# GLA intra-chunk scores: 64×64 diagonal blocks gathered in a compact buffer and placed into `scores` at the end, with new masks, matmul blocks and milestones

A Trainium2 kernel in raw Bass, reviewed for correctness before it was run.

## The reference

~~~python
import math
import numpy as np
import jax
import jax.numpy as jnp
from jax import lax
D_MODEL = 1024
BATCH = 1
SEQ = 256
DEPTH = 2
DEC_BATCH = 1
DEC_SEQ = 64
PAST_LEN = 256
CHUNK = 64
Q_BLOCK = 128
EPS = 1e-6
NEG_INF = -1e30
H_A = 4
DK_A = 32
DV_A = 64
GLA_RANK = 16
GLA_TAU = 16.0
H_D = 4
DK_D = 64
DV_D = 128
H_R = 4
DK_R = 64
DV_R = 64
ROPE_BASE = 10000.0
D_FF = 2816
W_GLA = H_A * DV_A
W_DIFF = H_D * DV_D
W_RET = H_R * DV_R
D_MIX = W_GLA + W_DIFF + W_RET
IN_SPLITS = (GLA_RANK, H_A * DK_A, H_A * DK_A, W_GLA, W_GLA,
             2 * H_D * DK_D, 2 * H_D * DK_D, W_DIFF,
             H_R * DK_R, H_R * DK_R, W_RET, W_RET)
D_IN = 3344
kernel_name = 'hymba_gla_diff_retention_macaron_step'
def _rms_norm(x, g):
    xf = x.astype(jnp.float32)
    y = xf * lax.rsqrt(jnp.mean(xf * xf, axis=-1, keepdims=True) + EPS)
    return (y * g.astype(jnp.float32)).astype(x.dtype)
def _layer_norm(x, g):
    xf = x.astype(jnp.float32)
    xc = xf - jnp.mean(xf, axis=-1, keepdims=True)
    y = xc * lax.rsqrt(jnp.mean(xc * xc, axis=-1, keepdims=True) + EPS)
    return (y * g.astype(jnp.float32)).astype(x.dtype)
def _swiglu(h, w_up, w_down):
    gate, up = jnp.split(h @ w_up, 2, axis=-1)
    return (jax.nn.silu(gate) * up) @ w_down
def _to_chunks(x, c):
    b, t, h, d = x.shape
    return x.reshape(b, t // c, c, h, d).transpose(1, 0, 3, 2, 4)
def _from_chunks(o):
    n, b, h, c, d = o.shape
    return o.transpose(1, 0, 3, 2, 4).reshape(b, n * c, h, d)
def _rotary(x, pos):
    half = x.shape[-1] // 2
    inv = ROPE_BASE ** (-jnp.arange(half, dtype=jnp.float32) / half)
    ang = pos.astype(jnp.float32)[:, None] * inv[None, :]
    cos = jnp.cos(ang)[None, :, None, :]
    sin = jnp.sin(ang)[None, :, None, :]
    xf = x.astype(jnp.float32)
    x1, x2 = xf[..., :half], xf[..., half:]
    return jnp.concatenate([x1 * cos - x2 * sin, x1 * sin + x2 * cos], axis=-1).astype(x.dtype)
def _gla_chunked(q, k, v, log_a, s0):
    t = q.shape[1]
    c = min(CHUNK, t)
    tri = jnp.tril(jnp.ones((c, c), dtype=bool))
    def step(s, inp):
        qc, kc, vc, ac = inp
        b = jnp.cumsum(ac, axis=2)
        rel = jnp.where(tri[:, :, None], b[:, :, :, None, :] - b[:, :, None, :, :], -jnp.inf)
        scores = jnp.einsum('bhtsd,bhsd->bhts', qc[:, :, :, None, :] * jnp.exp(rel), kc)
        o = jnp.einsum('bhts,bhsv->bhtv', scores, vc) + jnp.einsum('bhtd,bhdv->bhtv', qc * jnp.exp(b), s)
        b_last = b[:, :, -1]
        s_new = jnp.exp(b_last)[..., None] * s + jnp.einsum(
            'bhsd,bhsv->bhdv', kc * jnp.exp(b_last[:, :, None, :] - b), vc)
        return s_new, o
    xs = tuple(_to_chunks(a.astype(jnp.float32), c) for a in (q, k, v, log_a))
    s_fin, o = lax.scan(step, s0.astype(jnp.float32), xs)
    return _from_chunks(o), s_fin.astype(s0.dtype)
def _retention_chunked(q, k, v, s0):
    t = q.shape[1]
    c = min(CHUNK, t)
    lg = jnp.log(1.0 - 2.0 ** (-5.0 - jnp.arange(H_R, dtype=jnp.float32)))
    idx = jnp.arange(c, dtype=jnp.float32)
    tri = idx[:, None] >= idx[None, :]
    dec = jnp.exp(jnp.where(tri[None], (idx[:, None] - idx[None, :])[None] * lg[:, None, None], -jnp.inf))
    q_dec = jnp.exp((idx[None, :] + 1.0) * lg[:, None])
    k_dec = jnp.exp((c - 1.0 - idx[None, :]) * lg[:, None])
    c_dec = jnp.exp(c * lg)
    def step(s, inp):
        qc, kc, vc = inp
        scores = jnp.einsum('bhtd,bhsd->bhts', qc, kc) * dec[None]
        o = jnp.einsum('bhts,bhsv->bhtv', scores, vc) + jnp.einsum(
            'bhtd,bhdv->bhtv', qc * q_dec[None, :, :, None], s)
        s_new = c_dec[None, :, None, None] * s + jnp.einsum(
            'bhsd,bhsv->bhdv', kc * k_dec[None, :, :, None], vc)
        return s_new, o
    xs = tuple(_to_chunks(a.astype(jnp.float32), c) for a in (q, k, v))
    s_fin, o = lax.scan(step, s0.astype(jnp.float32), xs)
    return _from_chunks(o), s_fin.astype(s0.dtype)
def _diff_attention(q, k, v, q_pos, k_pos, lam):
    b, tq = q.shape[0], q.shape[1]
    qb = min(Q_BLOCK, tq)
    nb = tq // qb
    kf = k.astype(jnp.float32) * DK_D ** -0.5
    vf = v.astype(jnp.float32)
    slopes = 2.0 ** (-8.0 * jnp.arange(1, H_D + 1, dtype=jnp.float32) / H_D)
    k_chunk = k_pos // CHUNK
    q_blocks = q.astype(jnp.float32).reshape(b, nb, qb, H_D, 2, DK_D).swapaxes(0, 1)
    p_blocks = q_pos.reshape(nb, qb)
    def one_block(args):
        qblk, pblk = args
        s = jnp.einsum('bqhmd,bkhmd->bmhqk', qblk, kf)
        dist = jnp.abs(pblk[:, None] - k_pos[None, :]).astype(jnp.float32)
        visible = k_chunk[None, :] <= (pblk // CHUNK)[:, None]
        s = jnp.where(visible, s - slopes[:, None, None] * dist, NEG_INF)
        p = jax.nn.softmax(s, axis=-1)
        a = p[:, 0] - lam * p[:, 1]
        return jnp.einsum('bhqk,bkhv->bqhv', a, vf)
    o = lax.map(one_block, (q_blocks, p_blocks))
    return o.swapaxes(0, 1).reshape(b, tq, H_D, DV_D)
def _mixer(h, l, P, past_k, past_v, s_gla0, s_ret0):
    b, t, _ = h.shape
    past_len = 0 if past_k is None else past_k.shape[1]
    pos = past_len + jnp.arange(t)
    z = h @ P['w_in'][l]
    offs = [int(o) for o in np.cumsum(IN_SPLITS)[:-1]]
    a_lr, gq, gk, gv, gr, dq, dk, dv, rq, rk, rv, rg = jnp.split(z, offs, axis=-1)
    q_a = gq.reshape(b, t, H_A, DK_A) * DK_A ** -0.5
    k_a = gk.reshape(b, t, H_A, DK_A)
    v_a = gv.reshape(b, t, H_A, DV_A)
    log_a = jax.nn.log_sigmoid((a_lr @ P['w_gla_a2'][l] + P['b_gla_a'][l]).astype(jnp.float32)) / GLA_TAU
    o_a, s_gla = _gla_chunked(q_a, k_a, v_a, log_a.reshape(b, t, H_A, DK_A), s_gla0)
    o_a = _rms_norm(o_a.astype(h.dtype), P['gla_norm'][l]).reshape(b, t, W_GLA) * jax.nn.silu(gr)
    q_d = dq.reshape(b, t, H_D, 2, DK_D)
    k_rows = dk.reshape(b, t, H_D, 2 * DK_D)
    v_rows = dv.reshape(b, t, H_D, DV_D)
    if past_k is None:
        k_all, v_all = k_rows, v_rows
    else:
        k_all = jnp.concatenate([past_k.astype(k_rows.dtype), k_rows], axis=1)
        v_all = jnp.concatenate([past_v.astype(v_rows.dtype), v_rows], axis=1)
    lam_p = P['diff_lambda'][l].astype(jnp.float32)
    lam_init = 0.8 - 0.6 * math.exp(-0.3 * l)
    lam = jnp.exp(jnp.sum(lam_p[0] * lam_p[1])) - jnp.exp(jnp.sum(lam_p[2] * lam_p[3])) + lam_init
    o_d = _diff_attention(q_d, k_all.reshape(b, past_len + t, H_D, 2, DK_D), v_all,
                          pos, jnp.arange(past_len + t), lam)
    o_d = (_rms_norm(o_d.astype(h.dtype), P['diff_subln'][l]) * (1.0 - lam_init)).reshape(b, t, W_DIFF)
    q_r = _rotary(rq.reshape(b, t, H_R, DK_R), pos)
    k_r = _rotary(rk.reshape(b, t, H_R, DK_R), pos) * DK_R ** -0.5
    v_r = rv.reshape(b, t, H_R, DV_R)
    o_r, s_ret = _retention_chunked(q_r, k_r, v_r, s_ret0)
    o_r = _layer_norm(o_r.astype(h.dtype), P['ret_norm'][l]).reshape(b, t, W_RET) * jax.nn.silu(rg)
    out = jnp.concatenate([o_a, o_d, o_r], axis=-1) @ P['w_out'][l]
    return out, k_rows, v_rows, s_gla, s_ret
def _layer(x, l, P, past_k, past_v, s_gla0, s_ret0):
    h = _rms_norm(x, P['ffn1_norm_pre'][l])
    x = x + 0.5 * _rms_norm(_swiglu(h, P['ffn1_w_up'][l], P['ffn1_w_down'][l]), P['ffn1_norm_post'][l])
    h = _rms_norm(x, P['mix_norm_pre'][l])
    m, k_rows, v_rows, s_gla, s_ret = _mixer(h, l, P, past_k, past_v, s_gla0, s_ret0)
    x = x + _rms_norm(m, P['mix_norm_post'][l])
    h = _rms_norm(x, P['ffn2_norm_pre'][l])
    x = x + 0.5 * _rms_norm(_swiglu(h, P['ffn2_w_up'][l], P['ffn2_w_down'][l]), P['ffn2_norm_post'][l])
    return x, k_rows, v_rows, s_gla, s_ret
def setup_inputs(seed: int = 0) -> dict:
    key = jax.random.key(seed)
    ks = jax.random.split(key, 24)
    f32 = jnp.float32
    def nrm(k, shape, scale):
        return jax.random.normal(k, shape, f32) * scale
    def gain(k, shape):
        return 1.0 + 0.05 * jax.random.normal(k, shape, f32)
    return {
        'x_prompt': nrm(ks[0], (BATCH, SEQ, D_MODEL), 1.0),
        'x_sample': nrm(ks[1], (DEC_BATCH, DEC_SEQ, D_MODEL), 1.0),
        'cache_diff_k': nrm(ks[2], (DEPTH, DEC_BATCH, PAST_LEN, H_D, 2 * DK_D), 1.0),
        'cache_diff_v': nrm(ks[3], (DEPTH, DEC_BATCH, PAST_LEN, H_D, DV_D), 1.0),
        'state_gla': nrm(ks[4], (DEPTH, DEC_BATCH, H_A, DK_A, DV_A), 1.0),
        'state_ret': nrm(ks[5], (DEPTH, DEC_BATCH, H_R, DK_R, DV_R), 1.0),
        'ffn1_norm_pre': gain(ks[6], (DEPTH, D_MODEL)),
        'ffn1_w_up': nrm(ks[7], (DEPTH, D_MODEL, 2 * D_FF), D_MODEL ** -0.5),
        'ffn1_w_down': nrm(ks[8], (DEPTH, D_FF, D_MODEL), D_FF ** -0.5),
        'ffn1_norm_post': gain(ks[9], (DEPTH, D_MODEL)),
        'mix_norm_pre': gain(ks[10], (DEPTH, D_MODEL)),
        'w_in': nrm(ks[11], (DEPTH, D_MODEL, D_IN), D_MODEL ** -0.5),
        'w_gla_a2': nrm(ks[12], (DEPTH, GLA_RANK, H_A * DK_A), GLA_RANK ** -0.5),
        'b_gla_a': nrm(ks[13], (DEPTH, H_A * DK_A), 0.1),
        'gla_norm': gain(ks[14], (DEPTH, H_A, DV_A)),
        'diff_lambda': nrm(ks[15], (DEPTH, 4, DK_D), 0.1),
        'diff_subln': gain(ks[16], (DEPTH, DV_D)),
        'ret_norm': gain(ks[17], (DEPTH, H_R, DV_R)),
        'w_out': nrm(ks[18], (DEPTH, D_MIX, D_MODEL), D_MIX ** -0.5),
        'mix_norm_post': gain(ks[19], (DEPTH, D_MODEL)),
        'ffn2_norm_pre': gain(ks[20], (DEPTH, D_MODEL)),
        'ffn2_w_up': nrm(ks[21], (DEPTH, D_MODEL, 2 * D_FF), D_MODEL ** -0.5),
        'ffn2_w_down': nrm(ks[22], (DEPTH, D_FF, D_MODEL), D_FF ** -0.5),
        'ffn2_norm_post': gain(ks[23], (DEPTH, D_MODEL)),
    }
def reference(x_prompt, x_sample, cache_diff_k, cache_diff_v, state_gla, state_ret,
              ffn1_norm_pre, ffn1_w_up, ffn1_w_down, ffn1_norm_post,
              mix_norm_pre, w_in, w_gla_a2, b_gla_a, gla_norm, diff_lambda, diff_subln,
              ret_norm, w_out, mix_norm_post,
              ffn2_norm_pre, ffn2_w_up, ffn2_w_down, ffn2_norm_post):
    P = {
        'ffn1_norm_pre': ffn1_norm_pre, 'ffn1_w_up': ffn1_w_up, 'ffn1_w_down': ffn1_w_down,
        'ffn1_norm_post': ffn1_norm_post, 'mix_norm_pre': mix_norm_pre, 'w_in': w_in,
        'w_gla_a2': w_gla_a2, 'b_gla_a': b_gla_a, 'gla_norm': gla_norm, 'diff_lambda': diff_lambda,
        'diff_subln': diff_subln, 'ret_norm': ret_norm, 'w_out': w_out, 'mix_norm_post': mix_norm_post,
        'ffn2_norm_pre': ffn2_norm_pre, 'ffn2_w_up': ffn2_w_up, 'ffn2_w_down': ffn2_w_down,
        'ffn2_norm_post': ffn2_norm_post,
    }
    bp = x_prompt.shape[0]
    xp, xs = x_prompt, x_sample
    kp, vp, gp, rp = [], [], [], []
    ksm, vsm, gsm, rsm = [], [], [], []
    for l in range(DEPTH):
        xp, k_, v_, g_, r_ = _layer(xp, l, P, None, None,
                                    jnp.zeros((bp, H_A, DK_A, DV_A), x_prompt.dtype),
                                    jnp.zeros((bp, H_R, DK_R, DV_R), x_prompt.dtype))
        kp.append(k_); vp.append(v_); gp.append(g_); rp.append(r_)
        xs, k_, v_, g_, r_ = _layer(xs, l, P, cache_diff_k[l], cache_diff_v[l], state_gla[l], state_ret[l])
        ksm.append(k_); vsm.append(v_); gsm.append(g_); rsm.append(r_)
    new_k_prompt = jnp.stack(kp)
    new_v_prompt = jnp.stack(vp)
    state_gla_prompt = jnp.stack(gp)
    state_ret_prompt = jnp.stack(rp)
    new_k_sample = jnp.stack(ksm)
    new_v_sample = jnp.stack(vsm)
    state_gla_sample = jnp.stack(gsm)
    state_ret_sample = jnp.stack(rsm)
    return (xp, xs, new_k_prompt, new_v_prompt, state_gla_prompt, state_ret_prompt,
            new_k_sample, new_v_sample, state_gla_sample, state_ret_sample)
_drawn_inputs = setup_inputs
def setup_inputs(seed=0):
    import zlib
    import numpy as np
    out = dict(_drawn_inputs(seed))
    spreads = {}
    factors = {'diff_lambda': 3.473}
    for name, (base, spread) in spreads.items():
        noise = np.random.default_rng([zlib.crc32(name.encode()), seed]).standard_normal(out[name].shape)
        drawn = base * np.exp(spread * noise) if base else spread * noise
        out[name] = jnp.asarray(drawn.astype(out[name].dtype))
    for name, factor in factors.items():
        out[name] = (out[name] * factor).astype(out[name].dtype)
    return out
~~~

## The kernel before

This version passed the check below.

Parts that the change does not touch are left out, as marked.

~~~python
from contextlib import ExitStack
import numpy as np
import concourse.bass as bass
from concourse import mybir
F32 = mybir.dt.float32
F32R = mybir.dt.float32r
U8 = mybir.dt.uint8
ACT = mybir.ActivationFunctionType
ALU = mybir.AluOpType
AX = mybir.AxisListType
P = 128
DEPTH, D, D_FF, D_IN = 2, 1024, 2816, 3344
T_P, T_S, PAST = 256, 64, 256
T = T_P + T_S
KD = D // P
KF = D_FF // P
TOK = (0, 128, 192)
EPS = 1e-6
RANK, H, DK_A, DV_A, DK_D, DV_D, DK_R, DV_R = 16, 4, 32, 64, 64, 128, 64, 64
C_BIAS, C_GLA, C_ATT, C_RET, C_LAM, C_ATT1, C_MAPS = 0, 1, 3, 4, 6, 7, 8
PARAMS = 6 * KD + 9
ROW_B = 6 * 2 * KD
ROW_GLA, ROW_ATT, ROW_RET = ROW_B + 2, ROW_B + 6, ROW_B + 8
ROWS = ROW_B + 12
THIRD = ((0, 8), (8, 15), (15, 22))
N_UP, N_DOWN, N_MIX, N_OUT = 2 * KF, 3 * KD, 27, KD
U_F1, U_MIX = 0, N_UP + N_DOWN
U_OUT = U_MIX + N_MIX
U_F2 = U_OUT + N_OUT
UNITS = U_F2 + N_UP + N_DOWN
SLOTS = 6
X_IN_BANK = (4, 5, 7)
X_BANK, Y_BANK = (0, 1, 4, 5, 7, 6), (0, 1, 4, 5, 7, 2)
G_F1, G_MIX = 0, KF + KD
G_OUT = G_MIX + N_MIX
G_F2 = G_OUT + N_OUT
GROUPS = G_F2 + KF + KD
GQ, GK, GV, RQ, RK, RV, GR, RG = 0, 1, 2, 4, 6, 8, 22, 24
DQ, DKK, DV = (10, 13, 16, 19), (11, 14, 17, 20), (12, 15, 18, 21)
NZ = 26
W_IN_TILE = (0, 1, 2, 3, 18, 19, 20, 21, 22, 23, 6, 10, 14, 7, 11, 15, 8, 12, 16, 9, 13, 17, 4, 5, 24, 25)
HEAD_AT = ((0, 2, "head64"), (2, 2, "head64"), (8, 1, "head128"), (9, 1, "head128"), (10, 1, "head128"), (11, 1, "head128"),
           (4, 2, "head64"), (6, 2, "head64"))
HEAD_ORDER = (2, 3, 4, 0, 1, 6, 7, 5)
STAT_HEADS = {"a": (0, 1, 6, 7, 2, 3, 4), "b": (5,)}
STAT_COLS = {"a": (0, 11), "b": (11, 12)}
STAT_BANK = {"a": 3, "b": 6}
LEVELS = (128, 64, 32, 16, 8, 4, 2, 1, 0)
SPLITS = DKK + DV + (GV, GV + 1, RV, RV + 1)
ATT = [(h, b) for h in range(H) for b in range(3)]
KEYS = (1, 2, 3)
BIAS_AT = (0, 128, 384)
OPENING = 4
PIECES = 8
G_BANK = tuple(v if v < OPENING + 2 else (v - OPENING - 2) % 3 for v in range(N_MIX))
G_PRIOR = tuple(max([w for w in range(v) if G_BANK[w] == G_BANK[v]], default=None) for v in range(N_MIX))
# ... lines 57 to 60 left out
SCHEDULE = (
# ... lines 62 to 86 left out
def milestones():
    pe, act, dve, pool = [], [], [], []
    for kind, *arg in SCHEDULE:
# ... lines 90 to 100 left out
            pool += ["dist0", "dist1"]
        elif kind == "weight":
            act.append(f"weight{n}")
            pool.append(f"qk{n}")
            if n < 6:
                pool.append(f"dist{n + 2}")
        elif kind == "level":
            pe.append(f"level{n}")
            dve.append(f"score{n}")
        elif kind == "gla_keys":
            act += ["from_start", "to_end"]
            dve += ["q_start", "k_end"]
        elif kind == "ketok":
            pe.append("ketok")
            act.append("ketok")
        elif kind in ("gla_state", "ret_state"):
            pe.append(kind)
            dve.append(kind)
        elif kind in ("gla_o", "rot", "ret_s", "ret_o"):
# ... lines 120 to 151 left out
MILESTONES = milestones()
READER = {"tok": ("act", "tok"), "rot": ("dve", "rot"), "ret_kt": ("act", "ret_kt"), "ketok": ("act", "ketok"), "ret_s": ("dve", "ret_s"),
          "ret_state": ("dve", "ret_state"), "ret_o": ("dve", "ret_o"), "ret_mu": ("dve", "ret_xc")}
SHARED = [(kind, "" if not arg else arg[0]) for kind, *arg in SCHEDULE if kind in READER]
def constants():
# ... lines 157 to 165 left out
    add("lam", np.tile(np.concatenate([lam, 1.0 - lam])[None, :], (P, 1)))
# ... lines 167 to 178 left out
    add("cos", np.cos(ang.astype(np.float32)))
    add("sin", np.sin(ang.astype(np.float32)))
    lg = np.log(1.0 - 2.0 ** (-5.0 - np.arange(H)))
    loc = np.concatenate([np.arange(T_P), np.arange(T_S)])
    last = np.concatenate([np.full(T_P, T_P - 1), np.full(T_S, T_S - 1)])
    for j in range(2):
        add(f"k_dec{j}", np.exp((last - loc)[None, :] * lg[2 * j + r // 64][:, None]))
    for j in range(2):
        add(f"q_dec{j}", np.exp((np.arange(T_S) + 1.0)[None, :] * lg[2 * j + r // 64][:, None]))
    for h in range(H):
        dt = r[None, :] - r[:, None]
        diag = np.where(dt >= 0, np.exp(np.maximum(dt, 0) * lg[h]), 0.0)
        samp = np.where((r[:, None] >= 64) & (r[None, :] >= 64), diag, 0.0)
        add(f"dec{h}", np.concatenate([diag, samp, diag, np.exp((dt + 128) * lg[h])], axis=1))
    def bias(qp, kp):
        return np.where(kp[None, :] // 64 <= qp[:, None] // 64, -np.abs(qp[:, None] - kp[None, :]), -1e30)
    b2 = bias(PAST + r % 64, np.concatenate([np.arange(PAST), PAST - 64 + r]))
    b2[:, PAST:PAST + 64] = -1e30
    add("bias", np.concatenate([bias(r, r), bias(128 + r, np.arange(256)), b2], axis=1))
    masks = []
    for c in LEVELS[1:]:
        if c:
            m = (r[:, None] // (2 * c) == r[None, :] // (2 * c)) & (r[:, None] % (2 * c) < c) & (r[None, :] % (2 * c) >= c)
        else:
            m = r[:, None] == r[None, :]
        s = m & (r[:, None] >= 64) & (r[None, :] >= 64)
        masks.append(np.concatenate([m, s, m], axis=1))
    return np.concatenate(parts, axis=1), at, np.concatenate(masks, axis=1).astype(np.uint8)
def build(nc, ins, outs, table_at):
    ctx = ExitStack()
    with ctx:
        def sb(name, shape, dt=F32):
            return ctx.enter_context(nc.sbuf_tensor(name, shape, dt))
        def sem(name):
            return ctx.enter_context(nc.semaphore(name))
        raw0 = (nc.sbuf_base + 31) // 32 * 32
        raw = [sb(f"raw{s}", [P, KD * P]) for s in range(SLOTS)]
        w_h = [sb(f"w_h{s}", [P, KD * P], F32R) for s in range(SLOTS)]
        w_l = [nc.alloc_sbuf_tensor_at(f"w_l{s}", [P, KD * P], F32R, offset=raw0 + s * 4 * KD * P) for s in range(SLOTS)]
        x = sb("x", [P, KD, T])
        y = sb("y", [P, KD, T])
        NCONST = sum(n for _, n in table_at.values())
        FIRST = table_at["rot"][0]
        N_PAR = 16 * 10
        const = sb("const", [P, NCONST])
        mask = sb("mask", [P, 8, 3 * P], U8)
        par = sb("par", [P, DEPTH, PARAMS])
        a2 = sb("a2", [RANK, DEPTH, P])
        lam_e = sb("lam_e", [P, DEPTH * 2])
        gains = [par[:, l, 0:6 * KD].rearrange("p (a k) -> p a k", a=6) for l in range(DEPTH)]
        smalls = [par[:, l, 6 * KD:PARAMS] for l in range(DEPTH)]
        rs = sb("rs", [P, T])
        var = sb("var", [P, 4])
        inv = sb("inv", [P, 4])
        ssum = sb("ssum", [P, T])
        ssum_x = sb("ssum_x", [P, T])
        sq_2 = sb("sq_2", [P, 2 * T])
        sq = [sq_2[:, 0:T], sq_2[:, T:2 * T]]
        base = nc.sbuf_base
        def placer(start):
            here = [start]
            def place(name, shape, dt=F32):
                size = (1 if dt == U8 else 4) * int(np.prod(shape[1:]))
                t = nc.alloc_sbuf_tensor_at(name, shape, dt, offset=here[0])
                here[0] += (size + 31) // 32 * 32
# ... lines 244 to 266 left out
        assert 4 * P * H <= (NZ - DQ[3]) * T and 2 * KD <= DQ[2]
        rv_tok = place("rv_tok", [P, 3, 256])
        rk_tok = place("rk_tok", [P, 3, 256])
        dk_tok = place("dk_tok", [P, 3, H, P])
        dv_tok = place("dv_tok", [P, 3, H, P])
        gv_tok = place("gv_tok", [P, 3, 256])
        gk_tok = place("gk_tok", [P, 3, P])
        scores = place("scores", [P, H, 4, P])
        probs = place("probs", [P, 2, 4 * P])
        probs_t = place("probs_t", [P, 3, P])
        kc_t = place("kc_t", [P, H, PAST])
        vc = place("vc", [P, 2, H * P])
        decay = place("decay", [P, T])
        wgt_0 = place("wgt_0", [P, T])
        qk_0 = place("qk_0", [P, 2, T])
        alr = ssum_x
        wgt = [wgt_0, ssum]
        qk_w = [qk_0, sq_2[:, :].rearrange("p (a t) -> p a t", a=2)]
        s0_a = place("s0_a", [P, DV_A])
# ... lines 286 to 295 left out
        ps = ctx.enter_context(nc.psum_tensor("ps", [P, 8, 512], F32))
        ps_g, ps_m = ps[:, 0:4, :], ps[:, 4:8, :]
        ps_stat, ps_rs = ps[:, 6, :], ps[:, 7, :]
        x_out = const[:, table_at["cos"][0]:table_at["cos"][0] + 3 * D].rearrange("p (i c) -> p i c", i=3)
        def half(i, hf):
            return i, slice(hf * 512, hf * 512 + 512)
        def slot(l, u):
# ... lines 303 to 345 left out
        def after(e, l, who, name):
            e.wait_ge(mix[who], l * len(MILESTONES[who]) + place_of[who][name])
        def then_pass(e):
            e.sem_inc(passed, 1)
        block = ctx.enter_context(nc.Block())
        rearr = lambda t: t[:, :, :].rearrange("p a b -> p (a b)")
        @block.sync
        def _(sp):
            def load(l, u, s, src, k):
                sp.wait_ge(w_used, l * UNITS + u + 1)
                sp.dma_start(raw[s][:, 0:k * P].rearrange("p (k c) -> p k c", k=k), src).then_inc(raw_in[s], 16)
            def columns(w, l, c, r0=0, r1=D):
# ... lines 358 to 362 left out
            def ffn(l, u0, w_up, w_down):
# ... lines 364 to 367 left out
                with sp.Fori(0, KD // 2) as i:
                    for b in range(2):
                        for t, (a, z_) in enumerate(THIRD):
                            u = u0 + N_UP + 3 * b + t
                            load(l, 6 * i + u, slot(l, u), columns(w_down, l, bass.ds(2 * P * i + b * P, P), a * P, z_ * P), z_ - a)
            sp.dma_start(x_in[:, 0:2, :], ins["x_prompt"][0].rearrange("(i p) c -> p i c", p=P)).then_inc(x_loaded, 16)
            sp.dma_start(x_in[0:64, 2, :], ins["x_prompt"][0, TOK[2]:T_P, :]).then_inc(x_loaded, 16)
            sp.dma_start(x_in[64:128, 2, :], ins["x_sample"][0]).then_inc(x_loaded, 16)
            for l in range(DEPTH):
                ffn(l, U_F1, ins["ffn1_w_up"], ins["ffn1_w_down"])
# ... lines 378 to 398 left out
        def hi(act, l, u, i=0):
            if u >= UNITS:
                l, u = l + 1, u - UNITS
            if l < DEPTH:
                s, cols = slot(l, u), blocks_of(u) * P
                act.wait_ge(raw_in[s], 16 * i + landed(l, u))
                act.activation(w_h[s][:, 0:cols], raw[s][:, 0:cols], ACT.Copy).then_inc(w_hi, 1)
        def lo(dve, l, u, i=0):
            if u >= UNITS:
# ... lines 408 to 413 left out
        def _(pool):
# ... lines 415 to 435 left out
            def qk(l, n):
                cols = slice(0, T_P if LEVELS[n] >= 64 else T)
                after(pool, l, "act", f"weight{n}")
                if n >= 2:
                    after(pool, l, "pe", f"level{n - 2}")
                w = wgt[n % 2][:, cols].rearrange("p (o t) -> p o t", o=1)
                mark("pool", pool.tensor_tensor(qk_w[n % 2][:, :, cols], z[:, GQ:GQ + 2, cols], w.broadcast_to([P, 2, w.shape[2]]),
                                                ALU.mult), f"qk{n}")
            for v in range(2):
                lo(pool, 0, v)
            for l in range(DEPTH):
                sum_x(l, 0)
                if l == 0:
                    for i in range(PIECES):
                        pool.wait_ge(w_used, SLOTS + 8 + 5 * i)
                        a, b = FIRST + i * (NCONST - FIRST) // PIECES, FIRST + (i + 1) * (NCONST - FIRST) // PIECES
                        pool.dma_start(const[:, a:b], ins["tables"][:, a:b]).then_inc(tables_loaded, 16)
                    for i in range(2):
                        pool.wait_ge(w_used, SLOTS + 8 + 5 * (PIECES + i))
                        pool.dma_start(mask[:, 4 * i:4 * i + 4, :].rearrange("p a b -> p (a b)"),
                                       ins["masks"][:, 12 * P * i:12 * P * (i + 1)]).then_inc(masks_loaded, 16)
                pool.wait_ge(w_used, SLOTS + l * UNITS + U_MIX)
                then_pass(pool)
                pool.dma_start(kc_raw, ins["cache_diff_k"][bass.ds(l, 1), 0].rearrange("a (i p) h d -> p (a i) (h d)", p=P)
                               ).then_inc(past_in, 16)
                pool.dma_start(vc[:, :, :], ins["cache_diff_v"][bass.ds(l, 1), 0].rearrange("a (i p) h d -> p (a i) (h d)", p=P)
                               ).then_inc(past_in, 16)
                pool.dma_start(s0_a[:, :], ins["state_gla"][bass.ds(l, 1), 0].rearrange("a h d v -> (a h d) v")
                               ).then_inc(past_in, 16)
                pool.dma_start(s0_r[:, :, :], ins["state_ret"][bass.ds(l, 1), 0].rearrange("a (j h) d v -> (a h d) j v", j=2)
                               ).then_inc(past_in, 16)
                add_y(l, 0)
                sum_x(l, 1)
                for kind, *arg in SCHEDULE:
                    n = arg[0] if arg else None
                    if kind == "logit":
                        dist(l, 0)
                        dist(l, 1)
                    elif kind == "past" and n == 1:
                        after(pool, l, "pe", "kct1")
                        then_pass(pool)
                        pool.memset(scores[:, :, :, :], 0.0).then_inc(mem_set, 1)
                    elif kind == "weight":
                        qk(l, n)
                        if n < 6:
                            dist(l, n + 2)
                    elif kind == "gla_state":
                        after(pool, l, "dve", "gla_state")
                        then_pass(pool)
                        for i, name in enumerate(("prompt", "sample")):
                            pool.dma_start(outs[f"state_gla_{name}"][bass.ds(l, 1), 0].rearrange("a h d v -> (a h d) v"),
                                           st_a[:, i, :]).then_inc(st_stored, 16)
                    elif kind == "tok" and n == 7:
                        after(pool, l, "act", "tok7")
                        then_pass(pool)
                        for t, name in ((dk_tok, "k"), (dv_tok, "v")):
                            o = outs[f"new_{name}_prompt"]
# ... lines 493 to 514 left out
        def _(pe):
# ... lines 516 to 521 left out
            def tile_part(s, bank, k0, k1, order=range(KD), xh=xn_h, xl=xn_l):
# ... lines 523 to 525 left out
                if k1 == KD:
                    mm.then_inc(w_used, 1)
            def opening_step(l, u0, n, i, order=range(KD), xh=xn_h, xl=xn_l):
                pe.wait_ge(xn_lo, (l * 4 + n) * KD + i + 1)
# ... lines 530 to 568 left out
            def ffn(l, u0, g0, norm, n, m):
# ... lines 570 to 581 left out
                def down_pair(i):
                    for b in range(2):
                        pe.wait_ge(evac, 2 * i + (l * GROUPS + g0 + KF + b - 1))
                        for t, (a, z_) in enumerate(THIRD):
# ... lines 586 to 588 left out
                            for k in range(a, z_):
                                mm = product(ps[:, 2 + b, 0:T], slot(l, u), k - a, hid_h[:, k, :], hid_l[:, k, :], k == 0, k == KF - 1)
                            mm.then_inc(w_used, 1)
                with pe.Fori(0, KD // 2 - 1) as i:
                    down_pair(i)
# ... lines 594 to 626 left out
            half_rows = lambda h: slice(64 * (h % 2), 64 * (h % 2) + 64)
            def heads_out(bank, j, sc, v_tok, s0, q0):
                pair = (2 * j, 2 * j + 1)
                out = lambda h: ps[half_rows(h), bank, :]
# ... lines 631 to 648 left out
            def mixer_step(l, kind, n):
# ... lines 650 to 661 left out
                elif kind == "tok":
                    pe.wait_ge(evac, l * GROUPS + G_MIX + SPLITS[n] + 2)
                    shared_free(l, kind, n)
                    for i in range(3):
                        mm = pe.transpose(bank3[:, i * P:(i + 1) * P], z[:, SPLITS[n], TOK[i]:TOK[i] + P], C("ident"))
                    mark("pe", mm, f"tok{n}")
                elif kind == "level":
                    if n < 8:
                        after(pe, l, "pool", f"qk{n}")
                    if n:
                        after(pe, l, "dve", f"score{n - 1}")
                    else:
                        after(pe, l, "act", "kct1")
                        after(pe, l, "dve", "minus")
                    qs, ks = (z[:, GQ, :], z[:, GK, :]) if n == 8 else (qk_w[n % 2][:, 0, :], qk_w[n % 2][:, 1, :])
                    todo = [(3, 0, 1)] if n == 0 else [(0, 1, 1), (2, 0, 0)] if n == 1 else [(0, 1, 1), (1, 2, 2), (2, 0, 0)]
                    for at, si, ti in todo:
                        for h in range(H):
                            r = slice(h * 32, h * 32 + 32)
                            mm = pe.matmul(ps_m[:, h, at * P:(at + 1) * P], ks[r, TOK[si]:TOK[si] + P],
                                           qs[r, TOK[ti]:TOK[ti] + P], start=True, stop=True)
                    mark("pe", mm, f"level{n}")
                elif kind == "ketok":
                    after(pe, l, "dve", "k_end")
                    shared_free(l, kind)
                    for i in range(3):
                        mm = pe.transpose(bank3[:, i * P:(i + 1) * P], qk_w[0][:, 1, TOK[i]:TOK[i] + P], C("ident"))
                    mark("pe", mm, "ketok")
                elif kind == "gla_state":
                    after(pe, l, "act", "ketok")
                    after(pe, l, "dve", "score8")
                    for i in range(2):
                        pe.matmul(ps[:, 4, 0:256], gk_tok[:, i, :], gv_tok[:, i, :], start=i == 0, stop=i == 1)
                    mark("pe", pe.matmul(ps[:, 4, 256:512], gk_tok[64:128, 2, :], gv_tok[64:128, 2, :], start=True, stop=True,
                                         skip_group_check=True), "gla_state")
                elif kind == "gla_o":
                    after(pe, l, "dve", "score8")
                    after(pe, l, "act", "tok9")
                    rows = lambda h: slice(h * 32, h * 32 + 32)
                    mark("pe", heads_out(5 + n, n, scores, gv_tok, lambda h: s0_a[rows(h), :], lambda h: q_s[rows(h), :]), f"gla_o{n}")
                elif kind == "rot":
                    pe.wait_ge(evac, l * GROUPS + G_MIX + RQ + n + 2)
                    shared_free(l, kind, n)
                    mark("pe", pe.matmul(bank3[:, 0:T], C("rot"), z[:, RQ + n, :], start=True, stop=True), f"rot{n}")
                elif kind == "ret_s":
                    after(pe, l, "dve", "rot3")
                    after(pe, l, "dve", f"ret_s{n - 1}" if n else "score8")
                    shared_free(l, kind, n)
                    q, k = z[:, RQ + n, :], z[:, RK + n, :]
                    for at, w, si, ti, st in ((256, 256, 0, 0, True), (0, 128, P, P, False), (128, 128, TOK[2], TOK[2], False)):
                        for hh, bank in ((0, 3), (1, 7)):
                            r = half_rows(hh)
                            mm = pe.matmul(ps[:, bank, at:at + w], k[r, si:si + P], q[r, ti:ti + w], start=st, stop=at == 128,
                                           skip_group_check=True)
                    mark("pe", mm, f"ret_s{n}")
                elif kind == "ret_kt":
# ... lines 718 to 806 left out
            for l in range(DEPTH):
                ffn(l, U_F1, G_F1, 0, 0, 0)
                opening(l, U_MIX, 1, 2, 1)
                pe.wait_ge(tables_loaded, PIECES * 16)
                for kind, *arg in SCHEDULE:
                    if kind == "part":
# ... lines 813 to 830 left out
        def _(act):
            act.dma_start(const[:, 0:FIRST], ins["tables"][:, 0:FIRST]).then_inc(x_loaded, 16)
            norms = ("ffn1_norm_pre", "ffn1_norm_post", "mix_norm_pre", "mix_norm_post", "ffn2_norm_pre", "ffn2_norm_post")
            for n, name in enumerate(norms):
                r = n * DEPTH * KD
                act.dma_start(par_in[r:r + DEPTH * KD, :], ins[name].rearrange("l (k p) -> (l k) p", p=P)).then_inc(par_loaded, 16)
            act.dma_start(par_in[ROW_B:ROW_B + DEPTH, :], ins["b_gla_a"]).then_inc(par_loaded, 16)
            act.dma_start(par_in[ROW_GLA:ROW_GLA + 2 * DEPTH, :], ins["gla_norm"].rearrange("l (j h) v -> (l j) (h v)", j=2)
                          ).then_inc(par_loaded, 16)
            act.dma_start(par_in[ROW_ATT:ROW_ATT + DEPTH, :], ins["diff_subln"]).then_inc(par_loaded, 16)
            act.dma_start(par_in[ROW_RET:ROW_RET + 2 * DEPTH, :], ins["ret_norm"].rearrange("l (j h) v -> (l j) (h v)", j=2)
                          ).then_inc(par_loaded, 16)
            act.dma_start(a2[:, :, :], ins["w_gla_a2"].rearrange("l r c -> r l c")).then_inc(lam_loaded, 16)
            act.dma_start(lam_in[:, :, :, :].rearrange("p l a b -> p (l a b)"),
                          ins["diff_lambda"].rearrange("(o l) a b -> o (l a b)", o=1).broadcast_to([P, DEPTH * 4 * DK_D])
                          ).then_inc(lam_loaded, 16)
            def tile(t, k):
                return t[:, k, :] if isinstance(k, int) else t[:, bass.ds(k, 1), :].rearrange("p a t -> p (a t)")
            def split_hi(l, n, k, src, gain):
                scale = 1.0 if gain is None else gains[l][:, gain, k:k + 1]
                dst = xw_h if gain is None else xn_h
                act.activation(dst[:, k, :], src[:, k, :], ACT.Copy, scale=scale).then_inc(xn_hi, 1)
            def root(l, n, half=False):
                act.wait_ge(ss_mm, l * 6 + n + 1)
                act.activation(var[:, 0:3], ps_stat[:, 0:3], ACT.Sqrt, scale=(4.0 if half else 1.0) / D).then_inc(ss_sqrt, 1)
            def pre(l, n, norm, m, u0):
                def square(k):
# ... lines 858 to 870 left out
            def y_tile(l, m, i, phase, bank, b, gain, used):
                act.wait_ge(w_used, used)
                act.wait_ge(y_acc, l * 3 * (KD - 1) + (m + (phase * (KD - 1) + 1)))
                act.activation(sq[b][:, :], ps[:, bank, 0:T], ACT.Square).then_inc(y_sq, 1)
                scale = gains[l][:, gain, m:m + 1] if i is None else gains[l][:, gain, bass.ds(m, 1)]
                act.activation(tile(y, m), ps[:, bank, 0:T], ACT.Copy, scale=scale).then_inc(evac, 1)
            def ffn(l, u0, norm, n):
                f, phase = norm // 4, norm // 2
                pre(l, n, norm, phase, u0)
                act.preload_act_table(ACT.Silu)
                def up_step(i, q, ahead, late):
# ... lines 882 to 888 left out
                    act.wait_ge(prod, v + (l * 2 + f) * KF + 1)
                    act.activation(tile(hid_h, v), up[q][:, :], ACT.Copy).then_inc(hid_hi, 1)
                up_step(0, 0, (6, 7), ())
                up_step(0, 1, (8,), ())
# ... lines 893 to 896 left out
                for v in range(KF - 4, KF):
# ... lines 898 to 902 left out
                    act.wait_ge(prod, (l * 2 + f) * KF + v + 1)
                    act.activation(hid_h[:, v, :], up[s][:, :], ACT.Copy).then_inc(hid_hi, 1)
                d0 = u0 + N_UP
                with act.Fori(0, KD // 2 - 1) as i:
# ... lines 907 to 913 left out
                if last:
                    for hf in range(2):
                        act.wait_ge(x_turn, hf + 1)
                        for i in range(3):
                            r, c = half(i, hf)
                            act.activation(x_out[:, r, c], ps[:, X_BANK[2 * i + hf], :], ACT.Copy).then_inc(x_turned, 1)
                for t in range(2):
                    hi(act, l, d0 + 3 * m + t + 5)
# ... lines 922 to 927 left out
            def mixer_step(l, kind, n):
# ... lines 929 to 934 left out
                elif kind == "tok":
                    dst = dk_tok[:, :, n, :] if n < 4 else dv_tok[:, :, n - 4, :] if n < 8 else \
                        (gv_tok if n < 10 else rv_tok)[:, :, n % 2 * P:(n % 2 + 1) * P]
                    after(act, l, "pe", f"tok{n}")
                    mark("act", act.activation(dst, rows3, ACT.Copy), f"tok{n}")
                elif kind == "logit":
                    after(act, l, "pe", "logit")
                    mark("act", act.activation(wgt[0][:, :], ps[:, 7, 0:T], ACT.Abs, bias=smalls[l][:, C_BIAS:C_BIAS + 1]), "abs")
                    act.drain()
                    act.activation(wgt[0][:, :], wgt[0][:, :], ACT.Exp, scale=-1.0)
                    act.drain()
                    mark("act", act.activation(wgt[0][:, :], wgt[0][:, :], ACT.Ln, bias=1.0), "softplus")
                elif kind == "weight":
                    c = LEVELS[n]
                    w = wgt[n % 2][:, 0:T_P if c >= 64 else T].rearrange("p (b c) -> p b c", c=2 * c)
                    after(act, l, "pool", f"dist{n}")
                    act.activation(w[:, :, 0:c], w[:, :, 0:c], ACT.Exp, scale=-1.0 / 16)
                    mark("act", act.activation(w[:, :, c:2 * c], w[:, :, c:2 * c], ACT.Exp, scale=1.0 / 16), f"weight{n}")
                elif kind == "gla_keys":
                    mark("act", act.activation(q_s[:, :], decay[:, T_P:T], ACT.Exp, scale=1.0 / 16), "from_start")
                    for i, t in enumerate((T_P - 1, T - 1)):
                        act.activation(tiny[:, i:i + 1], decay[:, t:t + 1], ACT.Copy, scale=1.0 / 16)
                        act.activation(tiny[:, 2 + i:3 + i], decay[:, t:t + 1], ACT.Exp, scale=1.0 / 16)
                    act.drain()
                    after(act, l, "pool", "qk6")
                    act.activation(wgt[0][:, 0:T_P], decay[:, 0:T_P], ACT.Exp, scale=-1.0 / 16, bias=tiny[:, 0:1])
                    mark("act", act.activation(wgt[0][:, T_P:T], decay[:, T_P:T], ACT.Exp, scale=-1.0 / 16, bias=tiny[:, 1:2]), "to_end")
                elif kind == "ketok":
                    after(act, l, "pe", "ketok")
                    mark("act", act.activation(gk_tok[:, :, :], rows3, ACT.Copy), "ketok")
                elif kind == "ret_kt":
                    after(act, l, "pe", f"ret_kt{n}")
                    mark("act", act.activation(rk_tok[:, :, n * P:(n + 1) * P], rows3, ACT.Copy), f"ret_kt{n}")
                elif kind == "att_s":
                    b, s = ATT[n][1], n % 2
# ... lines 970 to 1038 left out
            for hf in range(2):
                r, c = half(2, hf)
                act.wait_ge(y_turn, hf + 1)
                act.activation(x_in[:, r, c], ps[:, Y_BANK[4 + hf], :], ACT.Copy, scale=inv[:, 2:3]).then_inc(y_scaled, 1)
            for hf in range(2):
                r, c = half(1, hf)
# ... lines 1045 to 1048 left out
        def _(dve):
# ... lines 1050 to 1063 left out
            def lambda_sums():
# ... lines 1065 to 1070 left out
                dve.drain()
                dve.tensor_reduce(lam_e[:, :], lam_p[:, :, :], axis=AX.X, op=ALU.add).then_inc(lam_s, 1)
            def lambda_final():
                dve.wait_ge(lam_s, 2)
# ... lines 1075 to 1084 left out
                dve.drain()
            def tile(t, k):
                return t[:, k, :] if isinstance(k, int) else t[:, bass.ds(k, 1), :].rearrange("p a t -> p (a t)")
            def split_lo(l, n, k, src, gain, at):
                dve.wait_ge(xn_hi, l * 32 + (8 * n + at + 1))
                if gain is None:
                    i = dve.tensor_tensor(xw_l[:, k, :], src[:, k, :], xw_h[:, k, :], ALU.subtract)
# ... lines 1092 to 1142 left out
            def ffn(l, u0, g0, norm):
                f, phase = norm // 4, norm // 2
                def up_step(i, q, ahead, late):
                    v = 3 * i + q
                    dve.wait_ge(w_used, 6 * i + (SLOTS + l * UNITS + u0 + 2 * q + 2))
                    dve.tensor_tensor(gate[q][:, :], ps[:, 2 * q, 0:T], rs[:, :], ALU.mult).then_inc(up_mul, 1)
                    dve.tensor_tensor(up[q][:, :], ps[:, 2 * q + 1, 0:T], rs[:, :], ALU.mult).then_inc(evac, 1)
# ... lines 1150 to 1156 left out
                    dve.wait_ge(hid_hi, v + (l * 2 + f) * KF + 1)
                    dve.tensor_tensor(tile(hid_l, v), up[q][:, :], tile(hid_h, v), ALU.subtract).then_inc(hid_lo, 1)
                up_step(0, 0, (6, 7), ())
                up_step(0, 1, (8,), ())
# ... lines 1161 to 1164 left out
                for v in range(KF - 4, KF):
                    s, u = v % 3, u0 + 2 * v
                    dve.wait_ge(w_used, SLOTS + l * UNITS + u + 2)
                    dve.tensor_tensor(gate[s][:, :], ps[:, 2 * s, 0:T], rs[:, :], ALU.mult).then_inc(up_mul, 1)
                    dve.tensor_tensor(up[s][:, :], ps[:, 2 * s + 1, 0:T], rs[:, :], ALU.mult).then_inc(evac, 1)
# ... lines 1170 to 1206 left out
            def mixer_step(l, kind, n):
                bank3 = ps[:, 3, :]
                if kind == "logit":
                    after(dve, l, "act", "abs")
                    mark("dve", dve.tensor_scalar(qk_w[0][:, 0, :], ps[:, 7, 0:T], smalls[l][:, C_BIAS:C_BIAS + 1], 0.0, ALU.add, ALU.min),
                         "minus")
                    dve.drain()
                    after(dve, l, "act", "softplus")
                    dve.tensor_tensor(qk_w[0][:, 1, :], qk_w[0][:, 0, :], wgt[0][:, :], ALU.subtract)
                    dve.drain()
                    one = C("ones").broadcast_to([P, T_P])
                    la = qk_w[0][:, 1, :]
                    dve.tensor_tensor_scan(decay[:, 0:T_P], one[:, 0:T_P], la[:, 0:T_P], 0.0, ALU.mult, ALU.add)
                    mark("dve", dve.tensor_tensor_scan(decay[:, T_P:T], one[:, 0:T_S], la[:, T_P:T], 0.0, ALU.mult, ALU.add),
                         "decay")
                elif kind == "level":
                    flat = scores[:, :, :, :].rearrange("p h b c -> p h (b c)")
                    if n == 0:
                        dve.wait_ge(mem_set, l + 1)
                        then_pass(dve)
                        after(dve, l, "pe", "level0")
                        i = dve.tensor_copy(scores[:, :, 3, :], ps_m[:, :, 3 * P:4 * P])
                    else:
                        dve.drain()
                        after(dve, l, "pe", f"level{n}")
                        then_pass(dve)
                        for a, b in (((0, P), (2 * P, 3 * P)) if n == 1 else ((0, 3 * P),)):
                            m = mask[:, n - 1:n, a:b].broadcast_to([P, H, b - a])
                            i = dve.copy_predicated(flat[:, :, a:b], m, ps_m[:, :, a:b])
                    mark("dve", i, f"score{n}")
                elif kind == "gla_keys":
                    after(dve, l, "act", "from_start")
                    mark("dve", dve.tensor_tensor(q_s[:, :], q_s[:, :], z[:, GQ, T_P:T], ALU.mult), "q_start")
                    after(dve, l, "act", "to_end")
                    after(dve, l, "pe", "level6")
                    mark("dve", dve.tensor_tensor(qk_w[0][:, 1, :], z[:, GK, :], wgt[0][:, :], ALU.mult), "k_end")
                elif kind == "gla_state":
                    after(dve, l, "pe", "gla_state")
                    dve.wait_ge(past_in, (l + 1) * 64)
                    for h in range(H):
                        r, c = slice(32 * h, 32 * h + 32), slice(64 * h, 64 * h + 64)
                        dve.tensor_copy(st_a[r, 0, :], ps[r, 4, c])
                        i = dve.scalar_tensor_tensor(st_a[r, 1, :], s0_a[r, :], tiny[r, 3:4], ps[r, 4, 256 + 64 * h:320 + 64 * h],
# ... lines 1250 to 1329 left out
                elif kind == "spread":
# ... lines 1331 to 1336 left out
                    if n in (0, 1, 6, 7):
                        dve.drain()
                        after(dve, l, "act", "gates")
                        i = dve.tensor_tensor(y[:, n, :], y[:, n, :], z[:, GR + n if n < 2 else RG + n - 6, :], ALU.mult)
                    mark("dve", i, f"head{n}")
                elif kind == "lo":
                    split_lo(l, 2, n, y, None, HEAD_ORDER.index(n))
                elif kind == "ahead":
                    for v in (4, 5):
                        lo(dve, l, U_OUT + v)
            for l in range(DEPTH):
                begin(l, 0, 0, 0, U_F1, l > 0)
                ffn(l, U_F1, G_F1, 0)
                begin(l, 1, 2, 1, U_MIX, True)
                if l == 0:
                    dve.wait_ge(masks_loaded, 32)
                    then_pass(dve)
                    dve.wait_ge(tables_loaded, PIECES * 16)
                def z_tile(v):
                    src = ps[:, G_BANK[v], 0:T]
                    scale = DK_A ** -0.5 if v - 1 == GQ else 0.125 if v - 1 in DQ + (RK, RK + 1) else None
                    dve.wait_ge(w_used, SLOTS + l * UNITS + U_MIX + v + 1)
                    if v == 0:
                        dve.tensor_tensor(alr[0:RANK, :], src[0:RANK, :], rs[0:RANK, :], ALU.mult).then_inc(evac, 1)
                    elif scale is None:
# ... lines 1362 to 1390 left out
_INS = ["x_prompt", "x_sample", "cache_diff_k", "cache_diff_v", "state_gla", "state_ret",
# ... lines 1392 to 1394 left out
_OUTS = {
# ... lines 1396 to 1401 left out
def kernel(**inputs):
# ... lines 1403 to 1409 left out
    for name in _INS + ["tables", "masks"]:
        a = _np.ascontiguousarray(tables if name == "tables" else masks if name == "masks" else inputs[name])
        arrays[f"in_{name}_dram"] = a
        ins[name] = nc.dram_tensor(f"in_{name}_dram", a.shape, _mybir.dt.from_np(a.dtype), kind="ExternalInput").ap()
    for name, shape in _OUTS.items():
        outs[name] = nc.dram_tensor(f"out_{name}_dram", shape, F32, kind="ExternalOutput").ap()
# ... lines 1416 to 1419 left out
~~~

## The change

From level 2 on, every nonzero GLA score lies in a 64×64 diagonal block, so PE computes only those blocks and DVE merges 192 columns per head instead of 384. The merged blocks collect in `near`, a view of the attention buffer `probs`, which is idle during the levels. Level 1 is an unmasked 64×64 corner and becomes a plain copy. After level 8, ScalarE copies `near` into `scores` and marks `placed`, and `gla_o` waits for that.

~~~diff
--- before.py
+++ after.py
@@ -106,8 +106,10 @@
                 pool.append(f"dist{n + 2}")
         elif kind == "level":
             pe.append(f"level{n}")
             dve.append(f"score{n}")
+            if n == 8:
+                act.append("placed")
         elif kind == "gla_keys":
             act += ["from_start", "to_end"]
             dve += ["q_start", "k_end"]
         elif kind == "ketok":
@@ -194,16 +196,14 @@
         return np.where(kp[None, :] // 64 <= qp[:, None] // 64, -np.abs(qp[:, None] - kp[None, :]), -1e30)
     b2 = bias(PAST + r % 64, np.concatenate([np.arange(PAST), PAST - 64 + r]))
     b2[:, PAST:PAST + 64] = -1e30
     add("bias", np.concatenate([bias(r, r), bias(128 + r, np.arange(256)), b2], axis=1))
-    masks = []
-    for c in LEVELS[1:]:
-        if c:
-            m = (r[:, None] // (2 * c) == r[None, :] // (2 * c)) & (r[:, None] % (2 * c) < c) & (r[None, :] % (2 * c) >= c)
-        else:
-            m = r[:, None] == r[None, :]
-        s = m & (r[:, None] >= 64) & (r[None, :] >= 64)
-        masks.append(np.concatenate([m, s, m], axis=1))
+    masks, half = [], r // 64
+    for c in LEVELS[2:]:
+        t = 64 * half[:, None] + np.arange(64)[None, :]
+        s = r[:, None]
+        m = (s // (2 * c) == t // (2 * c)) & (s % (2 * c) < c) & (t % (2 * c) >= c) if c else s == t
+        masks.append(np.concatenate([m, m & (half[:, None] == 1), m], axis=1))
     return np.concatenate(parts, axis=1), at, np.concatenate(masks, axis=1).astype(np.uint8)
 def build(nc, ins, outs, table_at):
     ctx = ExitStack()
     with ctx:
@@ -220,9 +220,9 @@
         NCONST = sum(n for _, n in table_at.values())
         FIRST = table_at["rot"][0]
         N_PAR = 16 * 10
         const = sb("const", [P, NCONST])
-        mask = sb("mask", [P, 8, 3 * P], U8)
+        mask = sb("mask", [P, 7, 3 * 64], U8)
         par = sb("par", [P, DEPTH, PARAMS])
         a2 = sb("a2", [RANK, DEPTH, P])
         lam_e = sb("lam_e", [P, DEPTH * 2])
         gains = [par[:, l, 0:6 * KD].rearrange("p (a k) -> p a k", a=6) for l in range(DEPTH)]
@@ -272,8 +272,9 @@
         gv_tok = place("gv_tok", [P, 3, 256])
         gk_tok = place("gk_tok", [P, 3, P])
         scores = place("scores", [P, H, 4, P])
         probs = place("probs", [P, 2, 4 * P])
+        near = probs[:, :, :].rearrange("p s c -> p (s c)")[:, 0:H * 3 * 64].rearrange("p (h c) -> p h c", h=H)
         probs_t = place("probs_t", [P, 3, P])
         kc_t = place("kc_t", [P, H, PAST])
         vc = place("vc", [P, 2, H * P])
         decay = place("decay", [P, T])
@@ -449,12 +450,10 @@
                     for i in range(PIECES):
                         pool.wait_ge(w_used, SLOTS + 8 + 5 * i)
                         a, b = FIRST + i * (NCONST - FIRST) // PIECES, FIRST + (i + 1) * (NCONST - FIRST) // PIECES
                         pool.dma_start(const[:, a:b], ins["tables"][:, a:b]).then_inc(tables_loaded, 16)
-                    for i in range(2):
-                        pool.wait_ge(w_used, SLOTS + 8 + 5 * (PIECES + i))
-                        pool.dma_start(mask[:, 4 * i:4 * i + 4, :].rearrange("p a b -> p (a b)"),
-                                       ins["masks"][:, 12 * P * i:12 * P * (i + 1)]).then_inc(masks_loaded, 16)
+                    pool.wait_ge(w_used, SLOTS + 8 + 5 * PIECES)
+                    pool.dma_start(mask[:, :, :].rearrange("p a b -> p (a b)"), ins["masks"]).then_inc(masks_loaded, 16)
                 pool.wait_ge(w_used, SLOTS + l * UNITS + U_MIX)
                 then_pass(pool)
                 pool.dma_start(kc_raw, ins["cache_diff_k"][bass.ds(l, 1), 0].rearrange("a (i p) h d -> p (a i) (h d)", p=P)
                                ).then_inc(past_in, 16)
@@ -473,8 +472,9 @@
                         dist(l, 1)
                     elif kind == "past" and n == 1:
                         after(pool, l, "pe", "kct1")
                         then_pass(pool)
+                        pool.memset(near[:, :, :], 0.0)
                         pool.memset(scores[:, :, :, :], 0.0).then_inc(mem_set, 1)
                     elif kind == "weight":
                         qk(l, n)
                         if n < 6:
@@ -673,14 +673,23 @@
                     else:
                         after(pe, l, "act", "kct1")
                         after(pe, l, "dve", "minus")
                     qs, ks = (z[:, GQ, :], z[:, GK, :]) if n == 8 else (qk_w[n % 2][:, 0, :], qk_w[n % 2][:, 1, :])
-                    todo = [(3, 0, 1)] if n == 0 else [(0, 1, 1), (2, 0, 0)] if n == 1 else [(0, 1, 1), (1, 2, 2), (2, 0, 0)]
-                    for at, si, ti in todo:
+                    todo = [(tile, at, b) for at, tile in ((0, 1), (1, 2), (2, 0)) for b in range(2) if (at, b) != (1, 0)]
+                    if n == 0:
+                        todo = [(0, 3, 0)]
+                    elif n == 1:
+                        todo = [(1, 0, 0), (0, 2, 0)]
+                    for tile, at, b in todo:
                         for h in range(H):
                             r = slice(h * 32, h * 32 + 32)
-                            mm = pe.matmul(ps_m[:, h, at * P:(at + 1) * P], ks[r, TOK[si]:TOK[si] + P],
-                                           qs[r, TOK[ti]:TOK[ti] + P], start=True, stop=True)
+                            if n == 0:
+                                out, k, q = ps_m[:, h, 3 * P:4 * P], slice(0, P), slice(P, 2 * P)
+                            else:
+                                s0 = TOK[tile] + 64 * b
+                                t0 = s0 + 64 if n == 1 else s0
+                                out, k, q = ps_m[64 * b:64 * b + 64, h, 64 * at:64 * at + 64], slice(s0, s0 + 64), slice(t0, t0 + 64)
+                            mm = pe.matmul(out, ks[r, k], qs[r, q], start=True, stop=True, skip_group_check=True)
                     mark("pe", mm, f"level{n}")
                 elif kind == "ketok":
                     after(pe, l, "dve", "k_end")
                     shared_free(l, kind)
@@ -694,10 +703,9 @@
                         pe.matmul(ps[:, 4, 0:256], gk_tok[:, i, :], gv_tok[:, i, :], start=i == 0, stop=i == 1)
                     mark("pe", pe.matmul(ps[:, 4, 256:512], gk_tok[64:128, 2, :], gv_tok[64:128, 2, :], start=True, stop=True,
                                          skip_group_check=True), "gla_state")
                 elif kind == "gla_o":
-                    after(pe, l, "dve", "score8")
-                    after(pe, l, "act", "tok9")
+                    after(pe, l, "act", "placed")
                     rows = lambda h: slice(h * 32, h * 32 + 32)
                     mark("pe", heads_out(5 + n, n, scores, gv_tok, lambda h: s0_a[rows(h), :], lambda h: q_s[rows(h), :]), f"gla_o{n}")
                 elif kind == "rot":
                     pe.wait_ge(evac, l * GROUPS + G_MIX + RQ + n + 2)
@@ -949,8 +957,15 @@
                     w = wgt[n % 2][:, 0:T_P if c >= 64 else T].rearrange("p (b c) -> p b c", c=2 * c)
                     after(act, l, "pool", f"dist{n}")
                     act.activation(w[:, :, 0:c], w[:, :, 0:c], ACT.Exp, scale=-1.0 / 16)
                     mark("act", act.activation(w[:, :, c:2 * c], w[:, :, c:2 * c], ACT.Exp, scale=1.0 / 16), f"weight{n}")
+                elif kind == "level":
+                    if n == 8:
+                        after(act, l, "dve", "score8")
+                        from_near = near.rearrange("p h (b c) -> p h b c", c=64)
+                        for b in (0, 2):
+                            act.activation(scores[0:64, :, b, 0:64], from_near[0:64, :, b, :], ACT.Copy)
+                        mark("act", act.activation(scores[64:P, :, 0:3, 64:P], from_near[64:P, :, :, :], ACT.Copy), "placed")
                 elif kind == "gla_keys":
                     mark("act", act.activation(q_s[:, :], decay[:, T_P:T], ACT.Exp, scale=1.0 / 16), "from_start")
                     for i, t in enumerate((T_P - 1, T - 1)):
                         act.activation(tiny[:, i:i + 1], decay[:, t:t + 1], ACT.Copy, scale=1.0 / 16)
@@ -1219,21 +1234,24 @@
                     dve.tensor_tensor_scan(decay[:, 0:T_P], one[:, 0:T_P], la[:, 0:T_P], 0.0, ALU.mult, ALU.add)
                     mark("dve", dve.tensor_tensor_scan(decay[:, T_P:T], one[:, 0:T_S], la[:, T_P:T], 0.0, ALU.mult, ALU.add),
                          "decay")
                 elif kind == "level":
-                    flat = scores[:, :, :, :].rearrange("p h b c -> p h (b c)")
                     if n == 0:
                         dve.wait_ge(mem_set, l + 1)
                         then_pass(dve)
                         after(dve, l, "pe", "level0")
                         i = dve.tensor_copy(scores[:, :, 3, :], ps_m[:, :, 3 * P:4 * P])
+                    elif n == 1:
+                        dve.drain()
+                        after(dve, l, "pe", "level1")
+                        then_pass(dve)
+                        for at in (0, 2):
+                            i = dve.tensor_copy(scores[0:64, :, at, 64:P], ps_m[0:64, :, 64 * at:64 * at + 64])
                     else:
                         dve.drain()
                         after(dve, l, "pe", f"level{n}")
                         then_pass(dve)
-                        for a, b in (((0, P), (2 * P, 3 * P)) if n == 1 else ((0, 3 * P),)):
-                            m = mask[:, n - 1:n, a:b].broadcast_to([P, H, b - a])
-                            i = dve.copy_predicated(flat[:, :, a:b], m, ps_m[:, :, a:b])
+                        i = dve.copy_predicated(near, mask[:, n - 2:n - 1, :].broadcast_to([P, H, 3 * 64]), ps_m[:, :, 0:3 * 64])
                     mark("dve", i, f"score{n}")
                 elif kind == "gla_keys":
                     after(dve, l, "act", "from_start")
                     mark("dve", dve.tensor_tensor(q_s[:, :], q_s[:, :], z[:, GQ, T_P:T], ALU.mult), "q_start")
@@ -1348,9 +1366,9 @@
                 begin(l, 0, 0, 0, U_F1, l > 0)
                 ffn(l, U_F1, G_F1, 0)
                 begin(l, 1, 2, 1, U_MIX, True)
                 if l == 0:
-                    dve.wait_ge(masks_loaded, 32)
+                    dve.wait_ge(masks_loaded, 16)
                     then_pass(dve)
                     dve.wait_ge(tables_loaded, PIECES * 16)
                 def z_tile(v):
                     src = ps[:, G_BANK[v], 0:T]
~~~

## The check

The check is the build for the chip, then a run in the instruction-level simulator with its race detector on. The run must end, and the outputs must be finite and agree with the reference within bounds. The ways it can end:

A. it passes
B. a data race: two accesses to the same memory (SBUF, PSUM or DRAM) that nothing orders, a PSUM bank conflict among them
C. a semaphore race: a wait that different increments can meet, or an increment or clear that is not ordered with a wait and can change what the wait sees
D. deadlock or hang: instructions wait on each other for ever, whether the build finds the cycle, the simulator stops, or the run times out
E. NaN or inf turns up in an output or on the way
F. wrong values: finite, but they differ from the reference by more than the check allows
G. a read of memory that was never written or still holds another tile's data, or an access out of bounds
H. the build refuses the kernel: no space, an operand or instruction that the hardware rules do not allow, or a check of the builder such as low-precision accumulation
I. the chip stops the program with an error

## The review, before the run

**Geometry.**
- For n ≥ 2 the blocks are (tile, at, b) = (1,0,0), (1,0,1), (2,1,1), (0,2,0), (0,2,1).
- Keys and queries both start at `TOK[tile] + 64 * b`. For at=1 that is 192+64 = 256, the sample tokens.
- Output goes to `ps_m[64b:64b+64, h, 64at:64at+64]`.
- Level 1 takes keys 128..191 against queries 192..255 (at 0), and keys 0..63 against queries 64..127 (at 2). DVE reads columns 0:64 and 128:192, which match.
- Level 0 keeps columns 384:512.

**Masks.** `LEVELS[2:]` has seven entries of 192 columns, matching `[P, 7, 3 * 64]`, and `n - 2` runs 0..6. `t = 64*half + 0..63` is the query inside the same half. The conditional covers the whole `&` chain, so c=0 never divides. Levels 32..1 plus the diagonal cover all t ≥ s. One DMA gives 16, and the wait is now 16.

**Placement.**
- Rows 0:64 go to columns 0:64 of blocks 0 and 2. Rows 64:128 go to columns 64:128 of blocks 0..2.
- Level 1 owns rows 0:64, columns 64:128, so nothing overlaps. The rest stays zero from the memset, as before.
- The largest ScalarE pattern is [64,4,3,64], three free dimensions.

**PE rules.** K=32 at row 32h with M=64 at column 0 or 64 already has a precedent in `heads_out` with `s0_a[rows(h), :]`. Each bank 4+h is only written by row tile 32h during the levels, so two row tiles do not share a bank. All groups are single matmuls with start and stop.

**Ordering of `near`.**
- Pool clears it after `kct1` and before the `scores` memset that increments `mem_set`. DVE waits `mem_set` at level 0.
- In layer 1, `kct1` follows all PE reads of `probs` from layer 0.
- DVE drains between levels. ScalarE waits for `score8`.

**Ordering of `scores` and the banks.** `gla_o` waits for `placed`, which implies `score8`, so banks 5 and 6 are free. `gla_state` still waits for `score8` before writing bank 4.

**Milestones and deadlock.** `placed` is appended at level 8 and marked once there. Lengths come from the list, so layer 1 counts shift consistently. ScalarE blocks at level 8 only on DVE and PE work at or before that schedule position, so the visible code has no cycle.

**Doubtful places.**
1. `gla_o` drops `after(pe, l, "act", "tok9")`. This holds if `tok9` precedes level 8 in ScalarE order, or if `gla_state`, which waits for `ketok`, precedes `gla_o` on PE. GV tiles come early (z tiles 2 and 3), and `gla_state` already reads `gv_tok` with only `ketok`, so one of these is likely.
2. `near` aliases `probs`. An attention step, or a hidden rotary temporary in `probs`, before level 8 would corrupt it. The levels hold banks 4–7, bank 3 is shared, and the projections use banks 0–2. Attention therefore has little room to start earlier. The schedule lines are not shown.
3. `copy_predicated(near, ..., ps_m[:, :, 0:3*64])` reads `ps_m[0:64, h, 64:128]`, which no level writes.
   - Banks 4 and 5 hold earlier data there, and bank 7 holds the logits (`ps[:, 7, 0:T]`).
   - Bank 6 (head 2) depends on the cached-key transposes or other hidden writers.
   - The mask is zero there, and `placed` never reads `near[0:64, :, 1, :]`. Even a NaN could not reach `scores`. Only a strict check on read operands would object.

The least trusted place is the unwritten PSUM corner in bank 6, followed by the `probs` alias.

**Numerics.** The same products are selected as before. Fewer out-of-block products are formed, so overflow exposure falls.

Chances: A 0.68, B 0.08, C 0.01, D 0.03, E 0.06, F 0.05, G 0.04, H 0.04, I 0.01.

Forecast: A

## The result

The version read memory that it had not written, or went out of bounds.

~~~text
RuntimeError: Attempt to read data for psum tensor ps (id: 1) accessed memory that's partially uninitialized
~~~

## The repair

A later version passed the same check. Against the failing version:

~~~diff
--- before.py
+++ after.py
@@ -668,19 +668,19 @@
                 elif kind == "level":
                     if n < 8:
                         after(pe, l, "pool", f"qk{n}")
                     if n:
                         after(pe, l, "dve", f"score{n - 1}")
                     else:
                         after(pe, l, "act", "kct1")
                         after(pe, l, "dve", "minus")
                     qs, ks = (z[:, GQ, :], z[:, GK, :]) if n == 8 else (qk_w[n % 2][:, 0, :], qk_w[n % 2][:, 1, :])
-                    todo = [(tile, at, b) for at, tile in ((0, 1), (1, 2), (2, 0)) for b in range(2) if (at, b) != (1, 0)]
+                    todo = [(tile, at, b) for at, tile in ((0, 1), (1, 2), (2, 0)) for b in range(2) if n == 2 or (at, b) != (1, 0)]
                     if n == 0:
                         todo = [(0, 3, 0)]
                     elif n == 1:
                         todo = [(1, 0, 0), (0, 2, 0)]
                     for tile, at, b in todo:
                         for h in range(H):
                             r = slice(h * 32, h * 32 + 32)
                             if n == 0:
                                 out, k, q = ps_m[:, h, 3 * P:4 * P], slice(0, P), slice(P, 2 * P)
~~~

## Why

**The fault.** From level 2 on, DVE merges the blocks with one rectangular read: `i = dve.copy_predicated(near, mask[:, n - 2:n - 1, :].broadcast_to([P, H, 3 * 64]), ps_m[:, :, 0:3 * 64])`. Per head it covers 128 partitions by 192 columns, which is six blocks of 64×64.

PE fills only five of them. The comprehension for `todo` ends in `if (at, b) != (1, 0)`, and its output is `ps_m[64 * b:64 * b + 64, h, 64 * at:64 * at + 64]`. So `ps_m[0:64, h, 64:128]` is left out.

Levels 0 and 1 do not fill it either. Level 0 writes columns 384:512. Level 1 writes rows 0:64 at columns 0:64 and 128:192.

**How the message arises.** The tool reports that a read of `ps` was "partially uninitialized", which fits a read whose other five blocks are written. Among the reads of PSUM in the level steps, the copies at levels 0 and 1 cover only what PE has just written. The merge at levels 2 to 8 is the only one that reaches the gap, and level 2 in layer 0 reaches it first.

The heads sit in banks 4 to 7. Visible lines show earlier use that covers the gap in three of them. Tiles 4 and 5 of the mixer use banks 4 and 5 through `G_BANK`, and `ps[:, 7, 0:T]` holds the logits in bank 7. In bank 6, the bank of head 2, the visible uses outside the level steps and before level 2 in layer 0 are narrow statistics columns. By elimination bank 6 is the likely bank, but the message names neither bank nor instruction.

The earlier version had no gap. Its levels from 2 on wrote `[(0, 1, 1), (1, 2, 2), (2, 0, 0)]` as full 128×128 blocks, so all 384 columns that were read had been written.

**The repair.** One condition becomes `if n == 2 or (at, b) != (1, 0)`. At level 2 PE now also multiplies tokens 192..255 (`TOK[2] + 64 * 0`) by themselves into `ps_m[0:64, h, 64:128]`, for every head and in each layer. Levels 3 to 8 skip the block again and read the bytes that level 2 left.

That run also rules out a second explanation, that a `start=True` matmul in the same bank makes older bytes count as unwritten. Later levels issue such matmuls into the same banks and row quadrants, and their reads of the level-2 bytes pass.

The new product is never used. The middle mask block is `m & (half[:, None] == 1)`, which is zero in rows 0:64. The placement of those rows visits only `for b in (0, 2)`. The repair therefore makes the read defined and alters no score. It removes the unwritten read itself and leaves the check as it was. Correct values still rest on the mask and on the placement.

**Unrelated lines.** The repair leaves untouched the `placed` milestone, the dropped `tok9` wait, the alias of `near` on `probs`, the single mask DMA and `skip_group_check=True`, and the later version passes.

**Not settled.** The lines of `SCHEDULE` and the cached-key step are left out, so bank 6 is not proved to be the only bank concerned.

## On a chip

Probably only the checker objects: the stale bytes would be read, but the mask is zero there and `placed` never copies that block, so no output depends on them. This rests on the code, and on the Trainium skill's PSUM page, which says that bytes a matmul does not write keep their old data, readable by VectorE and ScalarE. That a masked-off element is ignored whatever it holds is not shown by any chip run.

## The review in hindsight

The review named the cause and chose another letter. Its third doubtful place says that the merge "reads `ps_m[0:64, h, 64:128]`, which no level writes", and it singles out bank 6.

The step that went wrong is the weight: "Only a strict check on read operands would object" was right, but it was followed by 0.04 for G. It reasoned about where the value goes: mask zero, block never placed, even a NaN harmless. That speaks against wrong values and NaN in an output, but not against a check made on the read itself, which looks at the source operand before any mask selects from it.

The other assumption was that bank 6 "depends on the cached-key transposes or other hidden writers". Those lines cannot be blamed on the review, but an unverified writer leaves the doubt open, and the forecast treated it as nearly closed.

The visible code weighed the other way. Bank 6 is `ps_stat`, which `root` reads only as `ps_stat[:, 0:3]`, while banks 4, 5 and 7 have visible wide uses. The removed `todo` had written every column that was read, so the change itself created the dependence on an older writer.

The geometry, mask and placement arguments stand. The later version passed with the same blocks, masks and placement, plus the one extra block at level 2.

## What to carry to other kernels

When a change narrows what a producer writes but keeps one rectangular read, count the blocks written against the blocks read, bank by bank, and name a writer for every gap. A zero mask on a predicated copy may keep a value out of the result, but it does not cover the read: the simulator refused the read although, by the code, no output depended on the masked-off block. Writing the gap once per layer, before the first read there, was enough for the check here, and the later levels read those bytes without complaint.
